# A change to a kernel

A Trainium2 kernel in raw Bass. Each change is traced through the code before it is run; then its result is given, and at the end why.

## The inputs

From the reference program:

~~~python
D_MODEL = 1024
BATCH = 1
SEQ = 512
DEPTH = 1
DEC_BATCH = 1
DEC_SEQ = 32
PAST_LEN = 256
CHUNK = 64
EPS = 1e-6
NEG = -1e30
N_HEADS_A = 16
N_KV_A = 4
GROUP_A = N_HEADS_A // N_KV_A
HEAD_DIM_A = D_MODEL // N_HEADS_A
WINDOW = 128
WIN_CHUNKS = WINDOW // CHUNK
BAND = (WIN_CHUNKS + 1) * CHUNK
N_HEADS_B = 4
DV_B = D_MODEL // N_HEADS_B
DK_B = DV_B // 2
GATE_RANK = 16
GATE_TAU = 16.0
GLA_BLOCK = 16
D_FF = (((8 * D_MODEL + 2) // 3 + 255) // 256) * 256
WA_Q = N_HEADS_A * HEAD_DIM_A
WA_KV = N_KV_A * HEAD_DIM_A
WB_K = N_HEADS_B * DK_B
WB_V = N_HEADS_B * DV_B
SPLIT_SIZES = (WA_Q, WA_KV, WA_KV, WB_K, WB_K, WB_V, WB_V, GATE_RANK, D_MODEL, D_MODEL)
SPLIT_POINTS = tuple(int(v) for v in np.cumsum(SPLIT_SIZES)[:-1])
P_IN = int(sum(SPLIT_SIZES))
kernel_name = "hybrid_swa_sink_gla_stream_step"
_drawn_inputs = setup_inputs
def setup_inputs(seed: int = 0) -> dict:
    key = jax.random.key(seed)
    ks = jax.random.split(key, 20)
    nrm = lambda k, shape, s: jax.random.normal(k, shape, jnp.float32) * s
    L = min(WINDOW, PAST_LEN)
    return {
        "x_prompt": nrm(ks[0], (BATCH, SEQ, D_MODEL), 1.0),
        "x_sample": nrm(ks[1], (DEC_BATCH, DEC_SEQ, D_MODEL), 1.0),
        "cache_swa_k": nrm(ks[2], (DEPTH, DEC_BATCH, L, N_KV_A, HEAD_DIM_A), 1.0),
        "cache_swa_v": nrm(ks[3], (DEPTH, DEC_BATCH, L, N_KV_A, HEAD_DIM_A), 1.0),
        "state_gla": nrm(ks[4], (DEPTH, DEC_BATCH, N_HEADS_B, DK_B, DV_B), 0.5),
        "w_in": nrm(ks[5], (DEPTH, D_MODEL, P_IN), D_MODEL ** -0.5),
        "w_a2": nrm(ks[6], (DEPTH, GATE_RANK, WB_K), GATE_RANK ** -0.5),
        "b_a": nrm(ks[7], (DEPTH, WB_K), 0.1),
        "g_q": 1.0 + nrm(ks[8], (DEPTH, HEAD_DIM_A), 0.02),
        "g_k": 1.0 + nrm(ks[9], (DEPTH, HEAD_DIM_A), 0.02),
        "sinks": nrm(ks[10], (DEPTH, N_HEADS_A), 0.5),
        "g_ob": 1.0 + nrm(ks[11], (DEPTH, DV_B), 0.02),
        "w_out": nrm(ks[12], (DEPTH, D_MODEL, D_MODEL), D_MODEL ** -0.5),
        "g_mix": 1.0 + nrm(ks[13], (DEPTH, D_MODEL), 0.02),
        "g_ffn": 1.0 + nrm(ks[14], (DEPTH, D_MODEL), 0.02),
        "w_gate": nrm(ks[15], (DEPTH, D_MODEL, D_FF), D_MODEL ** -0.5),
        "w_up": nrm(ks[16], (DEPTH, D_MODEL, D_FF), D_MODEL ** -0.5),
        "w_down": nrm(ks[17], (DEPTH, D_FF, D_MODEL), D_FF ** -0.5),
    }
def setup_inputs(seed=0):
    import zlib
    import numpy as np
    out = dict(_drawn_inputs(seed))
    spreads = {}
    factors = {'g_q': 40.533, 'sinks': 200.0, 'g_ob': 8.0, 'g_ffn': 4.048}
    for name, (base, spread) in spreads.items():
        noise = np.random.default_rng([zlib.crc32(name.encode()), seed]).standard_normal(out[name].shape)
        drawn = base * np.exp(spread * noise) if base else spread * noise
        out[name] = __import__('jax').numpy.asarray(drawn.astype(out[name].dtype))
    for name, factor in factors.items():
        out[name] = (out[name] * factor).astype(out[name].dtype)
    return out
~~~

## The kernel

This version passes the check below. Parts that the changes do not touch are left out, as marked.

~~~python
from contextlib import ExitStack
import numpy as np
import concourse.bass as bass
from concourse import mybir
F32 = mybir.dt.float32
F32R = mybir.dt.float32r
ALU = mybir.AluOpType
ACT = mybir.ActivationFunctionType
P = 128
D = 1024
SEQ = 512
DEC = 32
T = SEQ + DEC
TH = T // 2
KC = D // P
EPS = 1e-6
NEG = -1e30
HEADS_A, KV_A, HD = 16, 4, 64
CHUNK, WINDOW = 64, 128
HEADS_B, DK, DV = 4, 128, 256
# ... lines 21 to 25 left out
O_A1, O_GA, O_GB = 4608, 4624, 5648
RING = 4
LN_EXP, EXP_TANH = "natural_log_exp_and_others", "exp_and_others"
# ... lines 29 to 35 stand in the diff
    for h in range(HEADS_B):
        tiles += [("kB", h, [(O_KB + h * DK, P)]), ("qB", h, [(O_QB + h * DK, P)])]
        tiles += [("vB", 2 * h + f, [(O_VB + h * DV + f * P, P)]) for f in range(2)]
# ... lines 39 to 46 left out
N_IN = len(IN_TILES)
TILE_OF = {(kind, i): n for n, (kind, i, _) in enumerate(IN_TILES)}
OUT0 = N_IN
FF_GROUPS = [8, 7, 7]
GU0, DN0 = [], []
_n = OUT0 + KC
# ... lines 53 to 73 left out
def uses_before(n):
    return sum(USES[m] for m in range(n % 2, n, 2))
GH = HEADS_A // KV_A
UNITS = [(g, j) for g in range(KV_A) for j in range(NJ)]
NU = len(UNITS)
# ... lines 79 to 103 left out
def mixer_program(nc, x_prompt, x_sample, cache_k, cache_v, state, w_in, w_a2, b_a, g_q, g_k, sinks,
                  g_ob, w_out, g_mix, g_ffn, w_gate, w_up, w_down,
                  y_prompt, y_sample, nk_p, nv_p, ns_p, nk_s, nv_s, ns_s):
    with ExitStack() as ctx:
        def sem(name):
            return ctx.enter_context(nc.semaphore(name))
        def tensor(where, name, shape, dt=F32):
            return where.enter_context(nc.sbuf_tensor(name, shape, dt))
# ... lines 112 to 116 left out
        ident = tensor(ctx, "ident", [P, P])
        ones = tensor(ctx, "ones", [P, P])
# ... lines 119 to 121 left out
        sinkb = tensor(ctx, "sinkb", [P, HEADS_A])
        sq = tensor(ctx, "sq", [P, 2, T])
# ... lines 124 to 136 left out
        raw = tensor(mix, "raw", [P, 2, T])
# ... lines 138 to 144 left out
        srow = tensor(gla, "srow", [1, HEADS_A])
# ... lines 146 to 154 left out
        S = tensor(gla, "S", [P, 3, DV])
# ... lines 156 to 164 left out
        vB = tensor(gla, "vB", [P, 2, NJ, DV])
# ... lines 166 to 171 left out
        bias = tensor(att_mem, "bias", [P, HEADS_A, 2 * P])
# ... lines 173 to 180 left out
        sm = tensor(att_mem, "sm", [P, NB, GH])
        den = tensor(att_mem, "den", [P, NB, GH])
# ... lines 183 to 189 stand in the diff
        f_mem = ExitStack()
        x2T = tensor(f_mem, "x2T", [P, KC, T])
# ... lines 192 to 200 left out
        csum = [tensor(f_mem, f"csum{r}", [P, 2, HK, P]) for r in range(2)]
        csum4 = [tensor(f_mem, f"csum4{r}", [P, HK, P]) for r in range(2)]
# ... lines 203 to 210 stand in the diff
        c4_lo = tensor(f_mem, "c4_lo", [P, HK, P], F32R)
        c_hi.append(tensor(f_mem, "c_hi1", [P, 2, HK, P], F32R))
# ... lines 213 to 217 left out
        sg, tn = sq[:, 0, :], sq[:, 1, :]
        out_mem = ExitStack()
        tensor(out_mem, "gap_x2T", [P, KC, T])
        ytok = tensor(out_mem, "ytok", [P, 2, NJ, P])
        out_mem.close()
        G = [ctx.enter_context(nc.psum_tensor(f"G{s}", [P, 2 * 512], F32)) for s in range(2)]
# ... lines 224 to 229 stand in the diff
        def halves(ps):
            return ps[:, :].rearrange("p (b n) -> p b n", b=2)[:, :, 0:TH]
        def h2(ap):
            return ap.rearrange("p (b n) -> p b n", b=2)
        wload = [sem(f"wload{r}") for r in range(RING)]
# ... lines 235 to 237 left out
        set_free = [sem("set_free0"), sem("set_free1")]
        post_done = sem("post_done")
        in_x = [sem(f"in_x{j}") for j in range(NJ)]
        in_small = sem("in_small")
# ... lines 242 to 248 left out
        param_ok = sem("param_ok")
        x_sq = sem("x_sq")
        x_sums = sem("x_sums")
# ... lines 252 to 289 left out
        oa_ok = sem("oa_ok")
        tanh_ok = sem("tanh_ok")
        gb_used = sem("gb_used")
# ... lines 293 to 300 stand in the diff
        f_in = sem("f_in")
        f_hi_ok = sem("f_hi_ok")
# ... lines 303 to 309 stand in the diff
        s2_ok = [sem("s2_ok0"), sem("s2_ok1")]
        s3_ok = [sem("s3_ok0"), sem("s3_ok1")]
# ... lines 312 to 330 left out
        def raw_free(eng, n):
            before = n - RING
# ... lines 333 to 341 left out
        def _(sp):
            def load_rows(js):
                for j in js:
                    t0, nt = TOK[j]
                    src = x_sample[0] if j == SJ else x_prompt[0, t0:t0 + nt, :]
# ... lines 347 to 353 stand in the diff
                    (prow[B_A:B_A + 4, :], b_a[0].rearrange("(r n) -> r n", n=P)),
                    (prow[G_OB:G_OB + 2, :], g_ob[0].rearrange("(r n) -> r n", n=P)),
                    (prow[G_Q:G_Q + 1, :].rearrange("r (a n) -> r a n", a=2), twice(g_q)),
                    (prow[G_K:G_K + 1, :].rearrange("r (a n) -> r a n", a=2), twice(g_k)),
                    (srow[:, :], sinks)]:
                sp.dma_start(dst, src).then_inc(in_small, 16)
            def keys_out():
                sp.wait_ge(kt_out, 1)
                sp.dma_start(nk_p[0, 0].rearrange("t h d -> t (h d)"), kout[:, 0, :]).then_inc(out_sem, 16)
                sp.dma_start(nk_s[0, 0].rearrange("t h d -> t (h d)"), kout[0:DEC, 1, :]).then_inc(out_sem, 16)
                for dst, src in ((kST, kAT), (kcS, kcT)):
                    sp.dma_start(dst[0:HD, :, :], src[HD:P, :, :]).then_inc(k_swapped, 16)
                    sp.dma_start(dst[HD:P, :, :], src[0:HD, :, :]).then_inc(k_swapped, 16)
                for i in range(2):
                    n = TILE_OF["vA", i]
                    sp.wait_ge(set_free[n % 2], uses_before(n) + 2)
                sp.dma_start(nv_p[0, 0].rearrange("t h d -> t (h d)"), vA[:, SJ - 1, :]).then_inc(out_sem, 16)
                sp.dma_start(nv_s[0, 0].rearrange("t h d -> t (h d)"), vA[0:DEC, SJ, :]).then_inc(out_sem, 16)
# ... lines 372 to 378 stand in the diff
                for col, width in runs:
                    src = w_in[0, :, col:col + width].rearrange("(k p) n -> p k n", p=P)
                    sp.dma_start(wraw[:, n % RING, :, at:at + width], src).then_inc(
                        wload[n % RING], 32 // len(runs))
                    at += width
                if n == KEYS_OUT + 2 * RING:
                    keys_out()
                if n == RING - 1:
                    sp.wait_ge(const_dve, 4)
                    for dst, src in [(wa2[0:RANK, :], w_a2[0]),
                                     (wa2[RANK:2 * RANK, :], w_a2[0]),
                                     (kc_tok[:, :], cache_k[0, 0].rearrange("t h d -> t (h d)")),
# ... lines 391 to 413 stand in the diff
                weights(GU0[g] + 2 * i + 1, w_up, 0, KC, (FIRST[g] + i) * P)
# ... lines 415 to 426 stand in the diff
                    up_weights(g, i)
                for i in range(KC):
                    weights(DN0[g] + i, w_down, FIRST[g] * P, m, i * P)
            for i in range(KC - 1):
                sp.wait_ge(y_ok, i + 1)
                sp.dma_start(y_sample[0, :, i * P:(i + 1) * P], ytok[0:DEC, i % 2, SJ, :]).then_inc(y_out[i % 2], 16)
            c, r = slice(D - P, D), (KC - 1) % 2
            sp.wait_ge(y_end_ok, 1)
            sp.dma_start(y_prompt[0, 2 * P:SEQ, c].rearrange("(j p) n -> p j n", p=P), ytok[:, r, 2:4, :])\
                .then_inc(y_out[r], 16)
            sp.wait_ge(y_end_ok, 2)
            sp.dma_start(y_sample[0, :, c], ytok[0:DEC, r, SJ, :]).then_inc(y_out[r], 16)
        @block.gpsimd
        def _(pool):
            pool.memset(ident[:, :], 0.0).then_inc(pool_step, 1)
            pool.memset(cmask[:, :], 1.0).then_inc(pool_step, 1)
            pool.wait_ge(pool_step, 2)
            pool.affine_select(out=ident[:, :], in_=ident[:, :], compare_op=ALU.not_equal, fill=1.0,
# ... lines 445 to 460 left out
            def first_sums(q):
# ... lines 462 to 464 left out
                pool.dma_start(wraw[:, r1, 0:HK, :], csum[q % 2][:, 1], accum_op=ALU.add).then_inc(s3_ok[q % 2], 16)
            def second_sum(q):
                pool.wait_ge(s3_ok[q % 2], 16 * (q // 2 + 1))
                pool.dma_start(csum[q % 2][:, 1], csum[q % 2][:, 0], accum_op=ALU.add).then_inc(s2_ok[q % 2], 16)
            def last_sum(q):
                pool.wait_ge(neg4_ok, q + 1)
                pool.wait_ge(s2_ok[q % 2], 16 * (q // 2 + 1))
                pool.dma_start(csum4[q % 2][:, :, :], csum[q % 2][:, 1], accum_op=ALU.add).then_inc(s4_ok, 16)
# ... lines 473 to 494 left out
        def _(pe):
            def chunk(slot, ps, kc, last, b_hi, b_lo):
                for b in range(2):
                    cols = slice(b * TH, (b + 1) * TH)
                    o = ps[:, 512 * b:512 * b + TH]
                    pe.matmul(o, w_hi[:, slot, kc, :], b_hi[:, kc, cols], start=(kc == 0), stop=False)
                    pe.matmul(o, w_hi[:, slot, kc, :], b_lo[:, kc, cols], start=False, stop=False)
                    mm = pe.matmul(o, w_lo[:, slot, kc, :], b_hi[:, kc, cols], start=False, stop=(kc == last))
                return mm
            def low_rank_chunk(ps, kc):
                w = w_hi[:, 0, kc, 0:2 * RANK]
                for b in range(2):
                    cols = slice(b * TH, (b + 1) * TH)
                    o = ps[0:2 * RANK, 512 * b:512 * b + TH]
                    pe.matmul(o, w, h_hi[:, kc, cols], start=(kc == 0), stop=False)
                    mm = pe.matmul(o, w, h_lo[:, kc, cols], start=False, stop=(kc == KC - 1))
                return mm
# ... lines 512 to 532 stand in the diff
                                      ident[0:nt, 0:nt])
                mm.then_inc(x_turned, 1)
            for c in range(3):
                turn_input(c)
            def gate_logits(h):
                pe.wait_ge(set_free[0], 1)
# ... lines 539 to 542 left out
                for b in range(2):
                    mm = pe.matmul(X[h % 2][:, 512 * b:512 * b + TH], wa2[:, h * DK:(h + 1) * DK],
                                   a1T[:, b * TH:(b + 1) * TH], start=True, stop=True)
                mm.then_inc(z_done, 1)
            def second_use(n):
                ps = G[n % 2]
                pe.wait_ge(set_free[n % 2], uses_before(n) + 1)
                if IN_TILES[n][0] in ("vB", "vA"):
                    for j, (t0, nt) in enumerate(TOK):
                        mm = pe.transpose(ps[0:nt, j * P:(j + 1) * P], raw[:, n % 2, t0:t0 + nt], ident[:, :])
                else:
                    for b in range(2):
                        mm = pe.matmul(ps[:, 512 * b:512 * b + TH], head_ones[:, :],
                                       sq[:, n % 2, b * TH:(b + 1) * TH], start=True, stop=True)
                mm.then_inc(post_done, 1)
            def gla_scores(h):
# ... lines 559 to 576 left out
                pe.transpose(XB[2][0:DEC, P:2 * P], kT[:, h % 2, s], ident[:, :]).then_inc(gla_att, 1)
            def gla_updates(h):
                pe.wait_ge(gla_masked, h + 1)
                pe.wait_ge(gla_kot, h + 1)
                for f in range(2):
                    n = TILE_OF["vB", 2 * h + f]
                    pe.wait_ge(set_free[n % 2], uses_before(n) + 2)
# ... lines 584 to 588 left out
            def gla_outputs(h):
                pe.wait_ge(gla_state, h + 1)
                for f in range(2):
# ... lines 592 to 599 left out
                    mm = pe.matmul(XB[f][:, 0:DEC], Sin[:, h, v], qT[:, h % 2, SEQ:T], start=False, stop=True)
                mm.then_inc(gla_out, 1)
            def gla_squares(h):
                pe.wait_ge(gla_sum, h + 1)
                for b in range(2):
                    mm = pe.matmul(X[0][:, 512 * b:512 * b + TH], ones[:, :],
                                   sq[:, 0, b * TH:(b + 1) * TH], start=True, stop=True)
                mm.then_inc(gla_ssq, 1)
            def keys_out():
                pe.wait_ge(norm_done, NORMS.index(("post", TILE_OF["kA", 1])) + 1)
                pe.wait_ge(gla_norm, HEADS_B)
                for u in range(2):
                    pe.transpose(XB[0][:, u * P:(u + 1) * P], kAT[:, u, SEQ - P:SEQ], ident[:, :])
                    pe.transpose(XB[1][0:DEC, u * P:(u + 1) * P], kAT[:, u, SEQ:T], ident[:, :])
                    mm = pe.transpose(XB[2][:, u * P:(u + 1) * P], kc_tok[:, u * P:(u + 1) * P], ident[:, :])
                mm.then_inc(kt_done, 1)
            def unit_scores(u):
# ... lines 617 to 620 left out
                if j == 0:
                    pe.wait_ge(norm_done, NORMS.index(("post", TILE_OF["qA", 2 * g + 1])) + 1)
# ... lines 623 to 626 left out
                t0 = TOK[j][0]
                for a in range(2):
                    for par in range(2):
# ... lines 630 to 633 left out
                        if j == SJ:
                            pe.matmul(o[:, 0:P], q, old[hf, g // 2, :], start=True, stop=True)
                            mm = pe.matmul(o[:, P:P + DEC], q, keys[hf, g // 2, SEQ:T], start=True, stop=True)
                        else:
                            mm = pe.matmul(o[:, lo:hi], q, keys[hf, g // 2, t0 - P + lo:t0 - P + hi],
                                           start=True, stop=True)
                mm.then_inc(qk_done, 1)
            def unit_turn(u):
                g, j, nq, lo, hi = unit_shape(u)
                pe.wait_ge(prob_ok, u + 1)
                pe.wait_ge(smax_ok, min(u + 2, NU))
                if u >= 1:
                    pe.wait_ge(pt_copied, 2 * u)
                for a in range(2):
                    for par in range(2):
                        for kt in range(lo // P, 2):
                            nk = min(hi - kt * P, P)
                            c0 = (2 * par + kt) * P
                            mm = pe.transpose(PT[a][0:nk, c0:c0 + nq],
                                              prob[0:nq, u % NB, 2 * a + par, kt * P:kt * P + nk], ident[0:nq, 0:nq])
                    mm.then_inc(pt_done, 1)
            def unit_values(u, a):
                g, j, nq, lo, hi = unit_shape(u)
                pe.wait_ge(pt_copied, 2 * u + a + 1)
                if a == 0 and u >= 1:
                    pe.wait_ge(oa_ok, u)
                for kt in range(lo // P, 2):
# ... lines 661 to 665 left out
                    for par in range(2):
                        mm = pe.matmul(XB[3][par * HD:(par + 1) * HD, a * P:a * P + nq], v,
                                       probT[0:nk, a, par, kt, 0:nq], start=(kt == lo // P), stop=(kt == 1))
                mm.then_inc(pv_done, 1)
# ... lines 670 to 685 left out
            for u in range(NU + LAG):
# ... lines 687 to 690 left out
                if u < NU:
                    put(n, 0, unit_scores, u)
                if 1 <= u <= NU:
                    put(n, 3, unit_turn, u - 1)
            for n in range(N_IN):
                pe.wait_ge(w_split, n + 1)
                if n >= 2:
                    pe.wait_ge(set_free[n % 2], uses_before(n))
                for kc in range(KC):
                    if n == 0:
                        if kc == 0:
                            pe.wait_ge(param_ok, 2)
                        pe.wait_ge(h_ok, kc + 1)
                    if n == 0:
                        mm = low_rank_chunk(G[0], kc)
                    else:
                        mm = chunk(n % RING, G[n % 2], kc, KC - 1, h_hi, h_lo)
                    if kc == KC - 1:
# ... lines 709 to 723 stand in the diff
                pe.wait_ge(set_free[n % 2], uses_before(n))
                for kc in range(KC):
                    if i == 0:
                        pe.wait_ge(m_lo_ok, kc + 1)
                    m_hi, m_lo = (e_hi, e_lo) if kc < EARLY else (h_hi, h_lo)
# ... lines 729 to 738 stand in the diff
                              skip_group_check=adds)
                    pe.matmul(bank, a_hi[:, kc, :], b_lo[:, kc, :], start=False, stop=False, skip_group_check=adds)
                    mm = pe.matmul(bank, a_lo[:, kc, :], b_hi[:, kc, :], start=False,
                                   stop=(kc == HK - 1), skip_group_check=adds)
                if kcs[-1] == HK - 1:
# ... lines 744 to 750 stand in the diff
                mm.then_inc(x2_ssq, 1)
            def gate_up(q):
                g, n = PAIRS[q]
                s, r0, r1 = q % 2, n % RING, (n + 1) % RING
                b1, b5, b6, b7 = BANKS[bank_set(q)]
                k1, k2 = slice(0, HK), slice(HK, KC)
                if q == FIRST[g]:
                    pe.wait_ge(evicted, 6 * q)
                elif q >= 2:
# ... lines 760 to 762 left out
                if g >= 1 and q == FIRST[g] + 1:
                    for r in range(2):
                        pe.wait_ge(set_free[(n + r) % 2], uses_before(n + r))
# ... lines 766 to 778 left out
            def first_gate_up():
# ... lines 780 to 784 left out
                pe.wait_ge(set_free[1], uses_before(n))
# ... lines 786 to 790 left out
                pe.wait_ge(set_free[0], uses_before(n + 1))
# ... lines 792 to 806 left out
            def turn_rows(i):
# ... lines 808 to 811 left out
                for j, (t0, nt) in enumerate(TOK):
                    if i == KC - 1 and j == 2:
                        mm.then_inc(yt_done, 1)
                        pe.wait_ge(x_added, len(FF_GROUPS) * KC + 1)
                    at = (j + 3) * P if i == KC - 1 and j in (2, 3) else j * P
                    mm = pe.transpose(X[i % 2][0:nt, at:at + P], x2T[:, i, t0:t0 + nt], ident[:, :])
                mm.then_inc(yt_done, 1)
            for g, m in enumerate(FF_GROUPS):
# ... lines 820 to 824 left out
                for i in range(KC):
                    n = DN0[g] + i
                    pe.wait_ge(w_split, gemms(n + 1))
                    pe.wait_ge(set_free[n % 2], uses_before(n))
                    if i < 2:
                        pe.wait_ge(evicted, 6 * (FIRST[g] + m - 1))
                    for kc in range(m):
                        if i == 0:
                            pe.wait_ge(mid_ok, FIRST[g] + kc + 1)
                        mm = chunk(n % RING, G[n % 2], kc, m - 1, h_hi, h_lo)
                    mm.then_inc(gemm_done, 1)
# ... lines 836 to 842 left out
        def _(act):
# ... lines 844 to 848 left out
            def high_part(n):
                act.wait_ge(wload[n % RING], 32 * (n // RING + 1))
# ... lines 851 to 858 left out
            def negatives(q):
                _, n = PAIRS[q]
                act.wait_ge(wload[n % RING], 32 * (n // RING + 1))
# ... lines 862 to 866 left out
            def last_negative(q):
# ... lines 868 to 870 left out
                act.activation(csum4[q % 2][:, :, :], wraw[:, n % RING, HK:KC, :], ACT.Copy, scale=-1.0)\
# ... lines 872 to 875 left out
            def sums_high_part(q):
# ... lines 877 to 879 left out
                act.activation(c_hi[q % 2][:, :], csum[q % 2][:, :], ACT.Copy).then_inc(pair_hi, 1)
            def last_sum_high_part(q):
                act.wait_ge(s4_ok, 16 * (q + 1))
                if q >= 1:
                    act.wait_ge(prod_done, 7 * q)
# ... lines 885 to 903 stand in the diff
                    act.activation(x, x, ACT.Copy, scale=rt[0:TOK[j][1], j:j + 1])\
                        .then_inc(x_scaled_act, 1)
            act.wait_ge(param_ok, 1)
            for c in range(KC):
# ... lines 908 to 910 left out
                act.activation(h_hi[:, c, :], TURNED[c % 3][:, 0:T], ACT.Copy,
                               scale=param[:, G_MIX + c:G_MIX + c + 1]).then_inc(h_hi_ok, 1)
            high_part(3)
            def gate_logs(h):
# ... lines 915 to 917 left out
                act.activation(h2(tB[:, 0:T]), halves(X[h % 2]), ACT.Abs,
# ... lines 919 to 944 left out
            def gla_copy_keys(h):
                act.wait_ge(gla_att, h + 1)
                link(act.activation(kot[:, 0:4, :], XB[3].rearrange("p (c n) -> p c n", c=4), ACT.Copy))
                act.activation(kot[0:DEC, SJ, :], XB[2][0:DEC, P:2 * P], ACT.Copy).then_inc(gla_kot, 1)
            def gla_copy_out(h):
# ... lines 950 to 956 left out
                act.activation(sq[:, 1, :], obT[:, 2 * h + 1, :], ACT.Square).then_inc(gla_sq, 1)
# ... lines 958 to 960 left out
            def free_raw(n):
                last = [m for m in POST_TILES if m < n and m % 2 == n % 2]
                if last and IN_TILES[last[-1]][0] in ("kA", "qA"):
                    act.wait_ge(norm_done, NORMS.index(("post", last[-1])) + 1)
                elif last:
                    act.wait_ge(post_done, POST_TILES.index(last[-1]) + 1)
            def read_out(n):
# ... lines 968 to 971 left out
                if kind == "a1":
                    act.activation(h2(a1T[0:2 * RANK, :]), ps[0:2 * RANK], ACT.Copy).then_inc(set_free[s], 1)
                elif kind in ("kB", "qB"):
# ... lines 975 to 977 left out
                    act.activation(h2(dst), ps, ACT.Copy,
                                   scale=1.0 if kind == "kB" else float(DK) ** -0.5).then_inc(set_free[s], 1)
# ... lines 980 to 1019 left out
            def unit_copy(u, a):
# ... lines 1021 to 1025 left out
                if j < SJ and lo == 0:
                    act.activation(probT[:, a, :, :, :], src, ACT.Copy).then_inc(pt_copied, 1)
# ... lines 1028 to 1038 left out
            def merged_high_part(i):
                act.wait_ge(m_ok, i + 1)
                dst = e_hi if i < EARLY else h_hi
                act.activation(dst[:, i, :], obT[:, i, :], ACT.Copy).then_inc(m_hi_ok, 1)
            for n in range(N_IN):
# ... lines 1044 to 1046 left out
                if n >= 1 and IN_TILES[n - 1][0] in ("kA", "qA"):
                    act.wait_ge(set_free[(n - 1) % 2], uses_before(n - 1) + 2)
# ... lines 1049 to 1078 left out
                if n < N_IN - 1:
                    high_part(n + RING)
# ... lines 1081 to 1086 left out
            def copy_p1(q):
# ... lines 1088 to 1090 left out
                act.activation(p1[:, :], BANKS[bank_set(q)][0], ACT.Copy).then_inc(p1_ok, 1)
            for i in range(SOON, KC):
                merged_high_part(i)
            high_part(N_IN - 1 + RING)
# ... lines 1095 to 1104 stand in the diff
                    act.activation(fin[:, 0, :], x2T[:, i, 0:TH], ACT.Copy, scale=param[:, G_FFN + i:G_FFN + i + 1])
                    act.activation(fin[:, 1, :], x2T[:, i, TH:T], ACT.Copy, scale=param[:, G_NEG + i:G_NEG + i + 1])\
                        .then_inc(f01_in, 1)
                    act.wait_ge(f01_in, i - HK + 1)
                    act.activation(fb_hi[:, i - HK, 0:2], fin[:, 0:2], ACT.Copy).then_inc(f01_hi_ok, 1)
# ... lines 1110 to 1113 left out
                act.activation(sq[:, i % 2, :], x2T[:, i, :], ACT.Square).then_inc(x2_sq, 1)
                act.wait_ge(fin_ok, i + 1)
                dst, src = (fa_hi[:, i], fin[:, 0:2]) if i < HK else (fb_hi[:, i - HK, 2:5], fin[:, 2:5])
                act.activation(dst, src, ACT.Copy).then_inc(f_hi_ok, 1)
                if n + RING < GU0[0]:
                    high_part(n + RING)
# ... lines 1120 to 1138 left out
            def mid_high_part(q):
# ... lines 1140 to 1143 left out
                act.activation(h_hi[:, q - FIRST[g], :], tn, ACT.Copy).then_inc(mid_hi_ok, 1)
# ... lines 1145 to 1181 left out
            def rows_out(i):
# ... lines 1183 to 1194 left out
                act.activation(ytok[0:DEC, i % 2, SJ, :], X[i % 2][0:DEC, SEQ:SEQ + P], ACT.Copy).then_inc(y_ok, 1)
# ... lines 1196 to 1207 left out
        def _(dve):
# ... lines 1209 to 1213 left out
            def refine(x, r, t, done=None):
                link(dve.scalar_tensor_tensor(out=t, in0=x, scalar=-0.5, in1=r, op0=ALU.mult, op1=ALU.mult))
                link(dve.tensor_tensor(t, t, r, ALU.mult))
                ins = dve.scalar_tensor_tensor(out=r, in0=t, scalar=1.5, in1=r, op0=ALU.add, op1=ALU.mult)
# ... lines 1218 to 1221 left out
            dve.memset(ones[:, :], 1.0).then_inc(const_dve, 1)
            dve.memset(rv[:, 0:NJ], 1.0).then_inc(const_dve, 1)
# ... lines 1224 to 1231 left out
            link(dve.memset(reset[:, :, :], 1.0))
            link(dve.memset(reset[:, :, 0], 0.0))
            for k, j in enumerate(ROWS_DVE):
# ... lines 1235 to 1242 stand in the diff
            dve.wait_ge(setup_pe, 1)
            dve.tensor_copy(param[:, :], G[0][:, 0:24]).then_inc(param_ok, 1)
            dve.wait_ge(x_root, 1)
            for part in range(2):
                for j in SCALE_DVE:
                    x = xtok[0:TOK[j][1], j, part * D // 2:(part + 1) * D // 2]
                    dve.tensor_scalar(x, x, rt[0:TOK[j][1], j:j + 1], None, ALU.mult).then_inc(x_scaled_dve, 1)
# ... lines 1250 to 1262 stand in the diff
                link(dve.memset(att[a:b, SJ, 0:DEC], 0.0))
            dve.wait_ge(const_pool, 2)
            link(dve.tensor_scalar(rs[:, 0:2 * P], dist[:, :], -1.0, None, ALU.mult))
            link(dve.tensor_tensor(dist[:, :], dist[:, :], rs[:, 0:2 * P], ALU.max))
            def gate_sums(h):
# ... lines 1268 to 1270 left out
                dve.tensor_scalar(h2(tA[:, 0:T]), halves(X[h % 2]), param[:, B_A + h:B_A + h + 1], 0.0,
                                  ALU.add, ALU.min).then_inc(z_free, 1)
# ... lines 1273 to 1276 left out
                link(dve.tensor_tensor(lab[:, SJ, 1:DEC + 1], tA[:, SEQ:T], tC[:, SEQ:T], ALU.subtract))
                dve.tensor_tensor_scan(CB[:, h, :, :].rearrange("p c n -> p (c n)"),
                                       reset[:, :, :].rearrange("p c n -> p (c n)"),
                                       lab[:, :, :].rearrange("p c n -> p (c n)"), 0.0,
                                       ALU.mult, ALU.add).then_inc(cum_ok, 1)
            def gla_inputs(h, part):
# ... lines 1283 to 1305 left out
                if part == 0:
                    for kind in ("kB", "qB"):
                        n = TILE_OF[kind, h]
                        dve.wait_ge(set_free[n % 2], uses_before(n) + 1)
# ... lines 1310 to 1348 left out
            def gla_states(h):
# ... lines 1350 to 1352 left out
                add = lambda c: XB[c // 2][:, (c % 2) * DV:(c % 2 + 1) * DV]
# ... lines 1354 to 1547 left out
            def first_sum(q):
                r1 = (PAIRS[q][1] + 1) % RING
                dve.wait_ge(wload[r1], 32 * ((PAIRS[q][1] + 1) // RING + 1))
# ... lines 1551 to 1553 left out
                dve.tensor_tensor(csum[q % 2][:, 0], wraw[:, r1, 0:HK, :], wraw[:, r1, HK:KC, :], ALU.add)                    .then_inc(s1_ok, 1)
# ... lines 1555 to 1567 left out
            def evict_6(q):
# ... lines 1569 to 1571 left out
                dve.tensor_tensor(u2[:, :], b6, p1[:, :], ALU.add).then_inc(evicted, 1)
            def evict_7(q):
# ... lines 1574 to 1576 left out
                dve.tensor_tensor(up[:, TH:T], b7, u2[:, :], ALU.add).then_inc(evicted, 1)
                dve.wait_ge(evicted, 6 * q + 2)
                dve.tensor_tensor(up[:, TH:T], b5, up[:, TH:T], ALU.add).then_inc(evicted, 1)
# ... lines 1580 to 1582 left out
            def evict_4(q):
                dve.wait_ge(prod_done, 7 * q + 6)
                dve.tensor_tensor(up[:, 0:TH], BANKS[bank_set(q)][3], u2[:, :], ALU.add).then_inc(evicted, 1)
            def evict_3(q):
                dve.wait_ge(prod_done, 7 * q + 7)
                dve.tensor_tensor(sg[:, TH:T], BANKS[bank_set(q)][1], u2[:, :], ALU.add).then_inc(evicted, 1)
# ... lines 1589 to 1598 left out
            def last_rows(n):
                i, r = KC - 1, (KC - 1) % 2
                for b in range(2):
                    t = slice(b * TH, (b + 1) * TH)
                    link(dve.tensor_tensor(rs[:, t], G[n % 2][:, 512 * b:512 * b + TH], rv[:, t], ALU.mult))
                    dve.tensor_tensor(x2T[:, i, t], x2T[:, i, t], rs[:, t], ALU.add).then_inc(x_added, 1)
                dve.wait_ge(yt_done, KC + 1)
                dve.wait_ge(y_out[r], 32 * (i // 2))
                dve.tensor_copy(ytok[:, r, 2:4, :], X[r][:, SEQ + P:SEQ + 3 * P].rearrange("p (j n) -> p j n", n=P))\
                    .then_inc(y_end_ok, 1)
                dve.tensor_copy(ytok[0:DEC, r, SJ, :], X[r][0:DEC, SEQ:SEQ + P]).then_inc(y_end_ok, 1)
            dve.wait_ge(qk_done, NU)
            dve.wait_ge(out_sem, 64)
            link(dve.tensor_scalar(param[:, G_NEG:G_NEG + KC], param[:, G_FFN:G_FFN + KC], -1.0, None, ALU.mult))
# ... lines 1613 to 1620 stand in the diff
                    low_parts(0, 1, 2)
                elif i > HK:
# ... lines 1623 to 1635 left out
            def x2_mean_square():
                dve.wait_ge(x2_ssq, 1)
                mean_square(X[1], 1.0 / D, (norm_done, 1))
# ... lines 1639 to 1642 left out
            for g, m in enumerate(FF_GROUPS):
# ... lines 1644 to 1684 left out
                for i in range(KC):
# ... lines 1686 to 1693 left out
                    dve.tensor_tensor(h2(rs[:, :]), halves(G[n % 2]), h2(rv[:, :]), ALU.mult)\
                        .then_inc(set_free[n % 2], 1)
                    dve.wait_ge(set_free[n % 2], uses_before(n) + 1)
                    dve.tensor_tensor(x, x, rs[:, :], ALU.add).then_inc(x_added, 1)
# ... lines 1698 to 1722 left out
~~~

## The check

Each version is built for the chip and then run in the instruction-level simulator with its race detector on. The run must end, and the outputs must be finite and agree with the reference within bounds. A version can fail by a data race, a semaphore race, a deadlock, NaN or inf, wrong values, a read of memory that it has not written, or a refusal by the build. The simulator fills memory that was never written with NaN and refuses most reads of bytes that still belong to an earlier tile.

## Change 1, to the kernel above

~~~diff
--- before.py
+++ after.py
@@ -29,7 +29,10 @@
 TOK = [(j * P, P) for j in range(SEQ // P)] + [(SEQ, DEC)]
 NJ = len(TOK)
 SJ = NJ - 1
-ROWS_ACT, ROWS_DVE = (0, 2, 4), (1, 3)
+ROWS_ACT, ROWS_DVE = (4, 0, 2), (1, 3)
+RAW_ACT, RAW_DVE = (4, 1, 2), (0, 3)
+XTS = 4
+RAW_ORDER = (4, 0, 1, 2, 3)
 SCALE_ACT, SCALE_DVE = (0, 2), (1, 3, 4)
 def input_tiles():
     tiles = [("a1", 0, [(O_A1, RANK)])]
@@ -183,7 +186,8 @@
         rd = tensor(att_mem, "rd", [P, NB, GH])
         att_mem.close()
         rows = ExitStack()
-        tensor(rows, "gap_gaT", [P, 2 * KC, T])
+        tensor(rows, "gap_gaT", [P, KC, T])
+        xTr = tensor(rows, "xTr", [P, KC, T])
         xtok = tensor(rows, "xtok", [P, NJ, D])
         rows.close()
         mix.close()
@@ -203,8 +207,7 @@
         c_hi = [tensor(f_mem, "c_hi0", [P, 2, HK, P], F32R)]
         c_lo = [tensor(f_mem, "c_lo0", [P, 2, HK, P], F32R)]
         merge_mem = ExitStack()
-        xcol = tensor(merge_mem, "xcol", [P, 2, NJ, P])
-        xTi = tensor(merge_mem, "xTi", [P, 2, T])
+        xTi = tensor(merge_mem, "xTi", [P, XTS, T])
         fin = tensor(merge_mem, "fin", [P, 5, TH])
         merge_mem.close()
         c4_hi = tensor(f_mem, "c4_hi", [P, HK, P], F32R)
@@ -224,6 +227,8 @@
         X = [ctx.enter_context(nc.psum_tensor(f"X{s}", [P, 2 * 512], F32)) for s in range(2)]
         XB = [X[b // 2][:, 512 * (b % 2):512 * (b % 2) + 512] for b in range(4)]
         TURNED = [X[0], X[1], G[1]]
+        RAW = [X[0], X[1], G[1], X[0], G[0][:, P:P + KC * DEC]]
+        x_turned_dram = nc.dram_tensor("x_turned_dram", [P, KC, T], F32).ap()
         PT = [XB[2], XB[0]]
         BANKS = [[G[1][:, 0:TH], G[1][:, 512:512 + TH], G[0][:, 0:TH], G[0][:, 512:512 + TH]],
                  [X[0][:, 0:TH], X[0][:, 512:512 + TH], X[1][:, 0:TH], X[1][:, 512:512 + TH]]]
@@ -293,8 +298,10 @@
         m_ok = sem("m_ok")
         m_hi_ok = sem("m_hi_ok")
         m_lo_ok = sem("m_lo_ok")
-        xt_done = sem("xt_done")
-        xt_ok = sem("xt_ok")
+        x_raw = sem("x_raw")
+        x_raw_act = sem("x_raw_act")
+        x_raw_dve = sem("x_raw_dve")
+        xs_out = sem("xs_out")
         x2_sq = sem("x2_sq")
         x2_sum = sem("x2_sum")
         x2_ssq = sem("x2_ssq")
@@ -303,7 +310,7 @@
         f_ok = sem("f_ok")
         f01_in = sem("f01_in")
         f01_hi_ok = sem("f01_hi_ok")
-        in_xcol = [sem("in_xcol0"), sem("in_xcol1")]
+        in_xres = [sem(f"in_xres{r}") for r in range(XTS)]
         fin_ok = sem("fin_ok")
         x_added = sem("x_added")
         s1_ok = sem("s1_ok")
@@ -347,7 +354,7 @@
                     sp.dma_start(xtok[0:nt, j, :], src).then_inc(in_x[j], 16)
             def twice(g):
                 return g.unsqueeze(1).broadcast_to([1, 2, HD])
-            load_rows(range(NJ))
+            load_rows(RAW_ORDER)
             for dst, src in [
                     (prow[G_MIX:G_MIX + 8, :], g_mix[0].rearrange("(r n) -> r n", n=P)),
                     (prow[G_FFN:G_FFN + 8, :], g_ffn[0].rearrange("(r n) -> r n", n=P)),
@@ -372,7 +379,7 @@
             for n, (_kind, _i, runs) in enumerate(IN_TILES):
                 if n == 1:
                     sp.wait_ge(in_small, 16 * N_SMALL)
-                    sp.wait_ge(in_x[SJ], 16)
+                    sp.wait_ge(in_x[SJ - 1], 16)
                 if n >= RING:
                     raw_free(sp, n)
                 at = 0
@@ -391,23 +398,25 @@
                                      (vc[:, :], cache_v[0, 0].rearrange("t h d -> t (h d)")),
                                      (Sin[:, :, :], state[0, 0].rearrange("h k v -> k h v"))]:
                         sp.dma_start(dst, src).then_inc(in_caches, 16)
+                    sp.wait_ge(x_raw_act, len(RAW_ACT))
+                    sp.wait_ge(x_raw_dve, len(RAW_DVE))
+                    sp.dma_start(x_turned_dram, xTr[:, :, :]).then_inc(xs_out, 16)
             def weights(n, w, row0, kc, col):
                 raw_free(sp, n)
                 src = w[0, row0:row0 + kc * P, col:col + P].rearrange("(k p) n -> p k n", p=P)
                 sp.dma_start(wraw[:, n % RING, 0:kc, :], src).then_inc(wload[n % RING], 32)
             def residual(i):
-                if i >= 2:
-                    sp.wait_ge(xt_done, i - 1)
-                c = slice(i * P, (i + 1) * P)
-                sp.dma_start(xcol[:, i % 2, 0:SJ, :], x_prompt[0, :, c].rearrange("(j p) n -> p j n", p=P))\
-                    .then_inc(in_xcol[i % 2], 16)
-                sp.dma_start(xcol[0:DEC, i % 2, SJ, :], x_sample[0, :, c]).then_inc(in_xcol[i % 2], 16)
+                n = OUT0 + i - XTS
+                if i >= XTS:
+                    sp.wait_ge(set_free[n % 2], uses_before(n) + 1)
+                sp.dma_start(xTi[:, i % XTS, :], x_turned_dram[:, i, :]).then_inc(in_xres[i % XTS], 16)
             for i in range(RING):
                 weights(OUT0 + i, w_out, 0, KC, i * P)
             sp.wait_ge(gb_used, KC)
             sp.wait_ge(qk_done, NU)
-            residual(0)
-            residual(1)
+            sp.wait_ge(xs_out, 16)
+            for i in range(XTS):
+                residual(i)
             def gate_weights(g, i):
                 weights(GU0[g] + 2 * i, w_gate, 0, KC, (FIRST[g] + i) * P)
             def up_weights(g, i):
@@ -415,12 +424,11 @@
             for i in range(RING, KC):
                 weights(OUT0 + i, w_out, 0, KC, i * P)
                 if i in (RING + 1, RING + 3):
-                    residual(i // 2)
+                    residual(XTS + i // 2 - 2)
             for i in range(2):
                 gate_weights(0, i)
-                residual(RING + 2 * i)
+                residual(XTS + 2 + i)
                 up_weights(0, i)
-                residual(RING + 2 * i + 1)
             for g, m in enumerate(FF_GROUPS):
                 for i in range(0 if g else 2, m):
                     gate_weights(g, i)
@@ -512,21 +520,35 @@
             def keep_busy(ps, count):
                 for _ in range(count):
                     pe.matmul(ps, ones[:, :], ones[:, :], start=True, stop=True)
+            def turn_raw(j):
+                t0, nt = TOK[j]
+                pe.wait_ge(in_x[j], 16)
+                if j == 3:
+                    pe.wait_ge(x_raw_dve, 1)
+                for c in range(KC):
+                    mm = pe.transpose(RAW[j][:, c * nt:(c + 1) * nt], xtok[0:nt, j, c * P:(c + 1) * P],
+                                      ident[0:nt, 0:nt])
+                mm.then_inc(x_raw, 1)
             pe.wait_ge(const_pool, 1)
             pe.wait_ge(const_dve, 1)
-            pe.wait_ge(in_x[1], 16)
-            keep_busy(G[0][:, 640:640 + P], 10)
+            for j in RAW_ORDER:
+                turn_raw(j)
+            keep_busy(G[0][:, 640:640 + P], 4)
+            pe.wait_ge(x_raw_act, 1)
             pe.wait_ge(in_small, 16 * N_SMALL)
             pe.transpose(G[0][:, 0:24], prow[:, :], ident[0:24, 0:24])
-            pe.matmul(G[0][:, 512:512 + HEADS_A], ones[0:1, :], srow[:, :], start=True, stop=True)\
+            pe.matmul(G[0][:, 32:32 + HEADS_A], ones[0:1, :], srow[:, :], start=True, stop=True)\
                 .then_inc(setup_pe, 1)
-            pe.wait_ge(x_sums, len(ROWS_DVE))
-            keep_busy(X[1][:, 0:P], 11)
+            keep_busy(G[0][:, 640:640 + P], 9)
             def turn_input(c):
                 if c % (KC // 2) == 0:
                     pe.wait_ge(x_scaled_act, len(SCALE_ACT) * (1 + c // (KC // 2)))
                     pe.wait_ge(x_scaled_dve, len(SCALE_DVE) * (1 + c // (KC // 2)))
-                if c >= 3:
+                if c == 0:
+                    pe.wait_ge(x_raw_dve, 2)
+                elif c < 3:
+                    pe.wait_ge(x_raw_act, c + 1)
+                else:
                     pe.wait_ge(h_ok, c - 2)
                 for j, (t0, nt) in enumerate(TOK):
                     mm = pe.transpose(TURNED[c % 3][:, t0:t0 + nt], xtok[0:nt, j, c * P:(c + 1) * P],
@@ -709,15 +731,6 @@
                         mm.then_inc(gemm_done, 1)
                     for step, args in beside.get((n, kc), ()):
                         step(*args)
-            def turn_residual(i):
-                pe.wait_ge(in_xcol[i % 2], 32 * (i // 2 + 1))
-                if i == 0:
-                    pe.wait_ge(oa_ok, NU)
-                else:
-                    pe.wait_ge(xt_ok, i)
-                for j, (t0, nt) in enumerate(TOK):
-                    mm = pe.transpose(X[0][:, t0:t0 + nt], xcol[0:nt, i % 2, j, :], ident[0:nt, 0:nt])
-                mm.then_inc(xt_done, 1)
             for i in range(KC):
                 n = OUT0 + i
                 pe.wait_ge(w_split, n + 1)
@@ -729,10 +742,6 @@
                     mm = chunk(n % RING, G[n % 2], kc, KC - 1, m_hi, m_lo)
                     if kc == KC - 1:
                         mm.then_inc(gemm_done, 1)
-                    if i == 1 and kc == 2:
-                        turn_residual(0)
-                    if i >= 1 and kc == (6 if i == 1 else 4):
-                        turn_residual(i)
             def product(bank, a_hi, a_lo, b_hi, b_lo, adds=False, kcs=range(HK)):
                 for kc in kcs:
                     pe.matmul(bank, a_hi[:, kc, :], b_hi[:, kc, :], start=(kc == 0 and not adds), stop=False,
@@ -744,7 +753,6 @@
                     mm.then_inc(prod_done, 1)
             def x2_squares():
                 pe.wait_ge(x2_sum, KC)
-                pe.wait_ge(xt_ok, KC)
                 for b in range(2):
                     mm = pe.matmul(X[1][:, 512 * b:512 * b + TH], ones[:, :],
                                    rv[:, b * TH:(b + 1) * TH], start=True, stop=True)
@@ -885,19 +893,29 @@
                 act.activation(c4_hi[:, :, :], csum4[q % 2][:, :, :], ACT.Copy).then_inc(c4_hi_ok, 1)
             act.preload_act_table_set(LN_EXP)
             act.wait_ge(const_dve, 3)
+            def keep_raw(j):
+                t0, nt = TOK[j]
+                act.wait_ge(x_raw, RAW_ORDER.index(j) + 1)
+                act.activation(xTr[:, :, t0:t0 + nt], RAW[j].rearrange("p (c n) -> p c n", c=KC), ACT.Copy)\
+                    .then_inc(x_raw_act, 1)
             for k, j in enumerate(ROWS_ACT):
                 nt = TOK[j][1]
                 act.wait_ge(in_x[j], 16)
-                if k >= 2:
-                    act.wait_ge(x_sq, k - 1)
-                act.activation((G[1], X[0])[k % 2][0:nt, :], xtok[0:nt, j, :], ACT.Square,
+                if k >= 1:
+                    act.wait_ge(x_sq, k)
+                act.activation(sq[0:nt, :, :].rearrange("p a n -> p (a n)")[:, 0:D], xtok[0:nt, j, :], ACT.Square,
                                accum_out=rv[0:nt, j:j + 1]).then_inc(x_sq, 1)
+                if j == SJ:
+                    keep_raw(SJ)
+            keep_raw(1)
+            keep_raw(2)
             act.wait_ge(x_sq, len(ROWS_ACT))
             act.wait_ge(x_sums, len(ROWS_DVE))
             link(act.activation(rs[:, 0:NJ], rv[:, 0:NJ], ACT.Ln, scale=1.0 / D, bias=eps[:, :]))
             act.activation(rt[:, 0:NJ], rs[:, 0:NJ], ACT.Exp, scale=-0.5).then_inc(r_ok, 1)
             high_part(0)
             act.wait_ge(x_root, 1)
+            act.wait_ge(x_raw, NJ)
             for part in range(2):
                 for j in SCALE_ACT:
                     x = xtok[0:TOK[j][1], j, part * D // 2:(part + 1) * D // 2]
@@ -1095,10 +1113,6 @@
             act.wait_ge(out_sem, 64)
             for i in range(KC):
                 n = OUT0 + i
-                act.wait_ge(xt_done, i + 1)
-                if i >= 2:
-                    act.wait_ge(set_free[n % 2], uses_before(n))
-                act.activation(xTi[:, i % 2, :], X[0][:, 0:T], ACT.Copy).then_inc(xt_ok, 1)
                 act.wait_ge(set_free[n % 2], uses_before(n) + 1)
                 if i >= HK:
                     act.wait_ge(f_ok, i)
@@ -1235,8 +1249,13 @@
                 dve.wait_ge(in_x[j], 16)
                 if k >= 1:
                     dve.wait_ge(x_sums, k)
-                dve.tensor_tensor_reduce(X[1][:, :], xtok[:, j, :], xtok[:, j, :], 1.0, 0.0, ALU.mult, ALU.add,
+                dve.tensor_tensor_reduce(raw[:, :, :].rearrange("p a n -> p (a n)")[:, 0:D], xtok[:, j, :],
+                                         xtok[:, j, :], 1.0, 0.0, ALU.mult, ALU.add,
                                          rv[:, j:j + 1]).then_inc(x_sums, 1)
+                t0, nt = TOK[RAW_DVE[k]]
+                dve.wait_ge(x_raw, RAW_ORDER.index(RAW_DVE[k]) + 1)
+                dve.tensor_copy(xTr[:, :, t0:t0 + nt], RAW[RAW_DVE[k]].rearrange("p (c n) -> p c n", c=KC))\
+                    .then_inc(x_raw_dve, 1)
             dve.wait_ge(r_ok, 1)
             link(dve.tensor_scalar(rv[:, 0:NJ], rv[:, 0:NJ], 1.0 / D, EPS, ALU.mult, ALU.add))
             refine(rv[:, 0:NJ], rt[:, 0:NJ], rs[:, 0:NJ], x_root)
@@ -1250,13 +1269,14 @@
             dve.wait_ge(param_ok, 1)
             link(dve.tensor_scalar(param[:, G_Q:G_Q + 1], param[:, G_Q:G_Q + 1], HD ** -0.5, None, ALU.mult))
             link(dve.tensor_scalar(param[:, G_OB:G_OB + 2], param[:, G_OB:G_OB + 2], 0.25, None, ALU.mult))
-            dve.tensor_copy(sinkb[:, :], G[0][:, 512:512 + HEADS_A]).then_inc(param_ok, 1)
+            dve.tensor_copy(sinkb[:, :], G[0][:, 32:32 + HEADS_A]).then_inc(param_ok, 1)
             for c in range(KC):
                 dve.wait_ge(h_hi_ok, c + 1)
                 dve.scalar_tensor_tensor(out=h_lo[:, c, :], in0=TURNED[c % 3][:, 0:T],
                                          scalar=param[:, G_MIX + c:G_MIX + c + 1],
                                          in1=h_hi[:, c, :].bitcast(F32), op0=ALU.mult, op1=ALU.subtract)\
                     .then_inc(h_ok, 1)
+            dve.wait_ge(xs_out, 16)
             for a, b in ((DEC, 64), (64, P)):
                 dve.memset(kot[a:b, SJ, :], 0.0)
                 dve.memset(vB[a:b, :, SJ, :], 0.0)
@@ -1613,8 +1633,8 @@
             for i in range(KC):
                 n = OUT0 + i
                 dve.wait_ge(gemm_done, n + 1)
-                dve.wait_ge(xt_ok, i + 1)
-                dve.tensor_tensor(h2(x2T[:, i, :]), halves(G[n % 2]), h2(xTi[:, i % 2, :]), ALU.add)\
+                dve.wait_ge(in_xres[i % XTS], 16 * (i // XTS + 1))
+                dve.tensor_tensor(h2(x2T[:, i, :]), halves(G[n % 2]), h2(xTi[:, i % XTS, :]), ALU.add)\
                     .then_inc(set_free[n % 2], 1)
                 dve.wait_ge(set_free[n % 2], uses_before(n) + 1)
                 if i == KC - 1:
~~~

### Trace

1. Hunks in order.
 - Constants: `ROWS_ACT` reordered; `RAW_ACT`, `RAW_DVE`, `XTS = 4`, `RAW_ORDER` are new.
 - `rows`: the second half of the old gap becomes `xTr`; `xtok` keeps its offset.
 - `merge_mem`: `xcol` goes, `xTi` grows to four slots.
 - `RAW` PSUM views and `x_turned_dram`.
 - New semaphores `x_raw`, `x_raw_act`, `x_raw_dve`, `xs_out`, `in_xres`.
 - SP: load order, the n == 1 wait, the store of `xTr`, `residual` and its calls.
 - PE: `turn_raw`, keep-busy targets, sink columns 32:48, new `turn_input` waits; `turn_residual` removed, with the `xt_ok` wait.
 - ACT: squares into `sq`, `keep_raw`, an `x_raw` wait; the `xTi` copy removed.
 - DVE: squares into `raw`, two raw copies, sink columns, an `xs_out` wait, the residual wait.

2. Raw transposes. The order 4, 0, 1, 2, 3 gives `x_raw` = 1 to 5. Tile 4 writes G[0] columns 128 to 383, 8 × 32 values in the first bank. Tiles 0, 1, 2 fill X[0], X[1], G[1] with 1024 columns each, every 128-column block inside one bank. Tile 3 reuses X[0]. Could it overwrite tile 0 before the copy? `if j == 3: pe.wait_ge(x_raw_dve, 1)` closes this, since DVE's first copy is `RAW_DVE[0]` = 0. `ident` is covered by `const_pool` 1, which precedes the loop.

3. Counts on the readers. ACT squares row tile 4 and calls `keep_raw(SJ)`, needing `x_raw` 1; then it squares 0 and 2, and keeps 1 (needs 3) and 2 (needs 4). So `x_raw_act` 1, 2, 3 stand for tiles 4, 1, 2. DVE waits for 2, then 5. Does a cycle exist? DVE's first copy needs only PE's second turn, and PE's fifth turn needs that copy. ACT's third copy needs the fourth turn, which needs no ACT result. No cycle.

4. G[0] after the raw turns. Keep-busy writes columns 640 to 767, the second bank, while ACT may read columns 128 to 383 in the first: different banks, which the Trainium skill's PSUM page says run clean. The transpose of `prow` into columns 0:24 shares ACT's bank, but follows `pe.wait_ge(x_raw_act, 1)`. The sink matmul to 32:48 has `start=True` in the bank that now holds the parameters. That page says the flag clears bits, not data, and no group accumulates here, so columns 0:24 survive. `setup_pe` sits on this later matmul, so DVE's read follows both. The next keep-busy is in the second bank. G[0]'s next use, `low_rank_chunk`, waits `param_ok` 2, after the `sinkb` copy.

5. `turn_input`. Chunk 0 writes X[0], last read by DVE's copy of tile 3: `x_raw_dve` 2. Chunk 1 writes X[1], read by ACT for tile 1: `x_raw_act` 2. Chunk 2 writes G[1], tile 2: value 3. Chunk 3 goes on with `h_ok` 1. Each bank is covered. The removed `x_sums` wait guarded X[1] as DVE scratch, a use that has gone.

6. `xtok` is scaled in place. Could scaling overtake the raw turns? ACT gets `act.wait_ge(x_raw, NJ)`; DVE already waited for 5 in its second trip and scales later on its own queue. Squares in the other engine's rows end before `r_ok` or `x_root`. Closed.

7. Scratch. `sq` and `raw` hold 2 × 544 = 1088 values, at least 1024. Successive ACT squares are separated by `x_sq` k, and DVE's reduces by `x_sums` k. Later ACT use of `raw` follows the gemms, which follow all `h_ok`, after DVE's scratch writes. Operands are fp32 SBUF inputs and legal PSUM reads; `tensor_tensor_reduce` takes the same tensors as before.

8. `xTr` coverage: tokens 0 to 511 from four tiles, 512 to 543 from tile 4, all KC chunks. ACT writes three ranges and DVE two. SP waits `x_raw_act` 3 and `x_raw_dve` 2 before the store; all 17408 bytes per partition are written. SP waits `xs_out` 16 before reading DRAM back, so a DRAM read cannot be stale.

9. Overlay of `xTr`. It takes offsets 17408 to 34815 of the `rows` region, formerly a gap. Who writes there before the store has read it? DVE's memsets of `kot`, `vB`, `att` follow `dve.wait_ge(xs_out, 16)`. Others, such as `reset`, `wa2`, `Sin`, `srow` and Pool's constants, are written earlier, and their offsets, like those of ACT's first destinations, lie in left-out lines. The printed lines show no collision; this remains a possible B.

10. `xTi` slots. Slot i % 4 is refilled for i = 4 after `set_free[n % 2]` reaches `uses_before(n) + 1` with n = OUT0 + 0, which is DVE's add that reads slot 0. For i = 7, n = OUT0 + 3 is the reader of slot 3. DVE waits 16 × (i // 4 + 1): 16 for i = 0 to 3, 32 for i = 4 to 7. Each slot has its own semaphore and its second DMA follows the read of the first, so counts cannot mix.

11. Calls. Four initially; at i = 5, `residual(4)`; at i = 7, `residual(5)`; then `residual(6)`, `residual(7)`: all eight, once. Can SP stall? `residual(4)` needs the add of OUT0, whose weights and slot are already issued. `residual(6)` follows weights OUT0 + 8, needing the slot of OUT0 + 4 and the add of OUT0 + 2. `residual(7)` follows OUT0 + 10, needing the split of OUT0 + 6, and the add of OUT0 + 3. None needs a later residual by the printed lines; the old order placed `residual(7)` later still.

12. Removed waits. `x2_squares` lost `xt_ok`, which guarded X[0] against `turn_residual`; it writes X[1] from `rv`, and `x2_sum` KC remains. ACT's loop still waits on `set_free`, so its later writes over `xTi` follow DVE's adds.

13. `merge_mem` bytes: old 5120 + 4352 = 9472 before `fin`, now 8704, so no growth. The first DMAs now reach bytes 5120 to 8703 after `gb_used`, `qk_done` and `xs_out`, where formerly ACT wrote after `out_sem`. Does a tensor of the last attention units lie there? Its offsets are left out, so no collision follows.

14. `RAW[j].rearrange` is applied to whole PSUM tensors for tiles 0 to 3; Bass shows `tensor.rearrange`, so this is not held against the build.

15. Forecast: the printed handshakes all close, and a pass is expected. The riskiest shown access is tile 3 in X[0], closed by `pe.wait_ge(x_raw_dve, 1)`. The remaining doubt is a race through the overlays of `xTr` or the earlier-written `xTi` slots.

Verdict before the run: it passes the check (chance of passing: 66 in 100).

### Result

The version passed the check.

## Why change 1 passed

A near version failed with a data race:

~~~text
PsumBankConflict: PSUM bank conflict (core 0): Activation READ(G0) and the earlier PE WRITE(G0) both use PSUM bank 0, partitions 0-31, and nothing orders them: the earlier instruction is PE instruction #45 and engine Activation is only synchronized with PE instructions through #32.
Prior Instruction I-808 :  PE Matmult wait:S[in_small]>=112 out=[dt.float32@G0_set:[[1024, 128], [1, 24]]] in=[dt.float32@ident_set:[[128, 24], [1, 24]], dt.float32@prow_set:[[128, 24], [1, 128]]] start_tensor_calc=True stop_tensor_calc=True is_transpose=True tile_size=(32, 128) tile_position=(0, 0) 
[cut]
~~~

From that version to this one (the hunks that bear on the fault; 3 others are left out):

~~~diff
--- before.py
+++ after.py
@@ -535,7 +535,8 @@
                 turn_raw(j)
             keep_busy(G[0][:, 640:640 + P], 4)
+            pe.wait_ge(x_raw_act, 1)
             pe.wait_ge(in_small, 16 * N_SMALL)
             pe.transpose(G[0][:, 0:24], prow[:, :], ident[0:24, 0:24])
-            pe.matmul(G[0][:, 512:512 + HEADS_A], ones[0:1, :], srow[:, :], start=True, stop=True)\
+            pe.matmul(G[0][:, 32:32 + HEADS_A], ones[0:1, :], srow[:, :], start=True, stop=True)\
                 .then_inc(setup_pe, 1)
             keep_busy(G[0][:, 640:640 + P], 9)
@@ -547,5 +548,5 @@
                     pe.wait_ge(x_raw_dve, 2)
                 elif c < 3:
-                    pe.wait_ge(x_raw_act, c)
+                    pe.wait_ge(x_raw_act, c + 1)
                 else:
                     pe.wait_ge(h_ok, c - 2)
@@ -722,5 +723,4 @@
                         if kc == 0:
                             pe.wait_ge(param_ok, 2)
-                            pe.wait_ge(x_raw_act, 3)
                         pe.wait_ge(h_ok, kc + 1)
                     if n == 0:
@@ -901,9 +906,6 @@
                 act.activation(sq[0:nt, :, :].rearrange("p a n -> p (a n)")[:, 0:D], xtok[0:nt, j, :], ACT.Square,
                                accum_out=rv[0:nt, j:j + 1]).then_inc(x_sq, 1)
-            def keep_raw(j):
-                t0, nt = TOK[j]
-                act.wait_ge(x_raw, RAW_ORDER.index(j) + 1)
-                act.activation(xTr[:, :, t0:t0 + nt], RAW[j].rearrange("p (c n) -> p c n", c=KC), ACT.Copy)\
-                    .then_inc(x_raw_act, 1)
+                if j == SJ:
+                    keep_raw(SJ)
             keep_raw(1)
             keep_raw(2)
@@ -912,5 +914,4 @@
             link(act.activation(rs[:, 0:NJ], rv[:, 0:NJ], ACT.Ln, scale=1.0 / D, bias=eps[:, :]))
             act.activation(rt[:, 0:NJ], rs[:, 0:NJ], ACT.Exp, scale=-0.5).then_inc(r_ok, 1)
-            keep_raw(SJ)
             high_part(0)
             act.wait_ge(x_root, 1)
~~~

Tile 4's raw transposes go to `G[0][:, P:P + KC * DEC]`, the bank where PE next writes `prow` (columns 0:24) and the sinks (32:48). Columns are disjoint, so no data is overwritten, but the rule is by bank: the Trainium skill's PSUM page says a TensorE write and a ScalarE read of one bank and quadrant collide even at disjoint columns, and the message enforces the same.

Here `pe.wait_ge(x_raw_act, 1)` stands before the `prow` transpose, and `if j == SJ: keep_raw(SJ)` makes ACT's first `x_raw_act` increment the copy of tile 4. The keep-busy matmuls before that wait use columns 640 to 767, the other bank.

The near version called `keep_raw(SJ)` only after the `ACT.Exp`, and PE's first wait on that copy's own count was `pe.wait_ge(x_raw_act, 3)` at the first gemm, long after the `prow` transpose. The message's numbers fit: four tiles of 8 transposes make 32, the point ACT reached by waiting for tile 2; tile 3 ends at 40, four keep-busy matmuls at 44, and #45 is the `prow` transpose. With tile 4 now counted first, `turn_input` needs `c + 1`. A version with only the wait line removed: not run.

On a chip. No chip run of this version is shown, and a pass in the simulator leaves that open.

The trace in hindsight. Step 4 decided it: it set ACT's read of columns 128 to 383 beside the parameter writes in the same bank and closed it with `pe.wait_ge(x_raw_act, 1)`. Step 3 supplied the count that makes value 1 mean tile 4. Step 15 named tile 3 in X[0] as the riskiest access; the near run broke at the one step 4 had closed. Steps 9 and 13 rested on left-out offsets, and step 14 on unprinted builder behaviour. The pass settles them for the checker: no overlay collision was reported and the `rearrange` was accepted.

To carry over. When a new PSUM region shares a bank with other PE writes, find the wait that orders each reader of that bank against those writes, even if the columns are disjoint, and recount which producer each semaphore value stands for after a reorder.
